# A change to a kernel

A Trainium2 kernel in Tile. Each change is traced through the code before it is run; then its result is given, and at the end why.

## The inputs

From the reference program:

~~~python
D_MODEL = 1024
BATCH = 1
SEQ = 512
DEPTH = 1
GLA_HEADS = 4
GLA_DK = 128
GLA_DV = 256
GLA_GATE_RANK = 16
GLA_GATE_NORM = 16.0
GLA_CHUNK = 64
SWA_HEADS = 16
SWA_KV_HEADS = 4
SWA_HEAD_DIM = 64
SWA_WINDOW = 128
SWA_BLOCK = 128
ROPE_THETA = 500000.0
ROPE_DIM = SWA_HEAD_DIM // 4
PEER_HEADS = 8
PEER_NKEYS = 128
PEER_EXPERTS = PEER_NKEYS * PEER_NKEYS
PEER_QDIM = 256
PEER_TOPK = 16
PEER_TOKEN_BLOCK = 128
NORM_EPS = 1e-6
GLA_KW = GLA_HEADS * GLA_DK
GLA_VW = GLA_HEADS * GLA_DV
SWA_QW = SWA_HEADS * SWA_HEAD_DIM
SWA_KVW = SWA_KV_HEADS * SWA_HEAD_DIM
IN_SPLITS = (GLA_KW, GLA_KW, GLA_VW, GLA_VW, GLA_GATE_RANK, SWA_QW, SWA_KVW, SWA_KVW, D_MODEL, D_MODEL)
IN_WIDTH = sum(IN_SPLITS)
IN_SPLIT_POINTS = tuple(int(v) for v in np.cumsum(IN_SPLITS)[:-1])
kernel_name = 'hybrid_gla_swa_sink_peer'
_drawn_inputs = setup_inputs
def setup_inputs(seed: int = 0) -> dict:
    key = jax.random.key(seed)
    ks = jax.random.split(key, 17)
    f32 = jnp.float32
    nrm = lambda k, shape, scale: jax.random.normal(k, shape, f32) * scale
    return {
        'x': nrm(ks[0], (BATCH, SEQ, D_MODEL), 1.0),
        'norm_mix_g': 1.0 + nrm(ks[1], (DEPTH, D_MODEL), 0.02),
        'w_in': nrm(ks[2], (DEPTH, D_MODEL, IN_WIDTH), D_MODEL ** -0.5),
        'w_gk2': nrm(ks[3], (DEPTH, GLA_GATE_RANK, GLA_KW), GLA_GATE_RANK ** -0.5),
        'b_gk': nrm(ks[4], (DEPTH, GLA_KW), 0.1),
        'gla_norm_g': 1.0 + nrm(ks[5], (DEPTH, GLA_DV), 0.02),
        'q_norm_g': 1.0 + nrm(ks[6], (DEPTH, SWA_HEAD_DIM), 0.02),
        'k_norm_g': 1.0 + nrm(ks[7], (DEPTH, SWA_HEAD_DIM), 0.02),
        'attn_sinks': nrm(ks[8], (DEPTH, SWA_HEADS), 0.1),
        'w_branch_a': nrm(ks[9], (DEPTH, GLA_VW, D_MODEL), GLA_VW ** -0.5),
        'w_branch_b': nrm(ks[10], (DEPTH, SWA_QW, D_MODEL), SWA_QW ** -0.5),
        'w_out': nrm(ks[11], (DEPTH, D_MODEL, D_MODEL), D_MODEL ** -0.5),
        'norm_ffn_g': 1.0 + nrm(ks[12], (DEPTH, D_MODEL), 0.02),
        'w_peer_q': nrm(ks[13], (DEPTH, D_MODEL, PEER_HEADS * PEER_QDIM), D_MODEL ** -0.5),
        'peer_sub_keys': nrm(ks[14], (DEPTH, PEER_HEADS, 2, PEER_NKEYS, PEER_QDIM // 2), (PEER_QDIM // 2) ** -0.5),
        'peer_u': nrm(ks[15], (DEPTH, PEER_EXPERTS, D_MODEL), D_MODEL ** -0.5),
        'peer_v': nrm(ks[16], (DEPTH, PEER_EXPERTS, D_MODEL), D_MODEL ** -0.5),
    }
def setup_inputs(seed=0):
    import zlib
    import numpy as np
    out = dict(_drawn_inputs(seed))
    spreads = {}
    factors = {'norm_mix_g': 3.965,
     'b_gk': 4.169,
     'gla_norm_g': 8.0,
     'q_norm_g': 8.0,
     'k_norm_g': 8.0,
     'attn_sinks': 8.0,
     'norm_ffn_g': 8.0,
     'w_peer_q': 3.943,
     'peer_sub_keys': 3.952,
     'peer_u': 4.374,
     'peer_v': 3.92}
    for name, (base, spread) in spreads.items():
        noise = np.random.default_rng([zlib.crc32(name.encode()), seed]).standard_normal(out[name].shape)
        drawn = base * np.exp(spread * noise) if base else spread * noise
        out[name] = __import__('jax').numpy.asarray(drawn.astype(out[name].dtype))
    for name, factor in factors.items():
        out[name] = (out[name] * factor).astype(out[name].dtype)
    return out
~~~

## The kernel

This version passes the check below. Parts that the changes do not touch are left out, as marked.

~~~python
from contextlib import ExitStack
import numpy as np
import concourse.bass as bass
import concourse.tile as tile
from concourse import mybir
from concourse._compat import with_exitstack
F32 = mybir.dt.float32
F32R = mybir.dt.float32r
BF = mybir.dt.bfloat16
I32 = mybir.dt.int32
U32 = mybir.dt.uint32
AF = mybir.ActivationFunctionType
OP = mybir.AluOpType
AX = mybir.AxisListType
PSUM = bass.MemoryType.PSUM
DRAM = bass.MemoryType.DRAM
D = 1024
T = 512
NT = 4
KB = 8
EPS = 1e-6
NEG = -1e30
SM = dict(gmix=(0, 8), gffn=(8, 16), glag=(16, 18), bgk=(18, 22), qg=(22, 86), kg=(86, 150),
          sink=(150, 166), cos=(166, 198), sin=(198, 230))
NSM = 230
WB = (2, 3)
NGA = 6
NXU = 6
XNB = {0: (0, 1, 2, 3), 1: (4, 5), 2: (6, 7)}
RS = (2, 2, 3, 4, 5, 5, 5, 6, 6, 7, 8, 9, 9, 9, 11, 11, 11, 11, 12, 12, 12, 14, 14, 14, 15, 16)
DVELO = 20
NWARM = 11
POOLLO = 6
DS = (1, 3, 5, 7, 9, 11, 13, 16)
LO = ((0, 2, 16, 0), (2, 2, 8, 32), (4, 4, 4, 48), (8, 8, 1, 64))
GH = [[f"gk{h}", f"gq{h}", f"gv{h}", f"gv{h}"] for h in range(4)]
UNITS = (["skv"] * 4 + ["glr"] + ["sq"] * 8 + ["gr"] * 8 + ["gb"] * 8
         + GH[0] + GH[1] + ["wb"] * WB[0] + GH[2] + ["wb"] * (WB[1] - WB[0]) + GH[3] + ["wb"] * (8 - WB[1])
         + ["ga"] * NGA + ["wa", "ga"] * (8 - NGA) + ["wa"] * NGA + ["wo"] * 8 + ["wpq"] * 16)
NB = 128
N0 = 88
NRP = 10
NOO = 4
AHEAD = 3
LEAD = 17
TAIL = 5
SLACK = 3.0
DUTY = 0.97
LAND = 14.0
POOLQ = 9.0
GL = 6
HD = (3, 2, 2, 3, 2, 2, 2, 0, 0)
XG = 24
XR = 128 // XG
XS = -(-128 // XR)
XP_ = XG * XR
TG = 128 + XG
TB = 128 - XG
TD = T - TG
CT, CL = 32, 8
NGR = (TD - 128) // 4
NCT = (TD - 128 - CL) // CT
GA, GB = NCT * 4 * CT, (1 + 128 // CL) * 4 * CL
GO = GA + 4 * CL
assert NCT * CT + CL == TD - 128
CQ = CT // 4
PIECES = [(0, GA, 0, NCT * CT, CT), (GA, GA + GB, NCT * CT, TD, CL)] if CL < CT else [(0, GA + GB, 0, TD, CT)]
PHASES = [(0, N0), (N0, N0 + 20), (N0 + 20, NB)]
KEEP = N0 // 2 - NRP
VORD = [[*range(2 * KEEP, N0), *range(2 * KEEP)] if lo == 0 else [*range(lo, hi)] for lo, hi in PHASES]
QORD = [b // 4 for o in VORD for b in o[::4]]
DENSE = [(kind, b) for (lo, hi), o in zip(PHASES, VORD) for kind in "UV" for b in (range(lo, hi) if kind == "U" else o)]
assert KEEP % 2 == 0 and N0 % 4 == 0
@with_exitstack
def tile_block(ctx, tc, xT, wst, smalls, wgk2, keysT, uT, vv, uv_rows, out):
    nc = tc.nc
    ctx.enter_context(tc.manual_schedule())
    P = ctx.enter_context(tc.tile_pool(name="keep", bufs=1, side="left"))
    PS = ctx.enter_context(tc.tile_pool(name="psum", bufs=1, space=PSUM))
    sF = ctx.enter_context(ExitStack())
    F = sF.enter_context(tc.tile_pool(name="front", bufs=1, side="right"))
    xt = F.tile([128, KB, T], F32, name="xt", tag="gr")
    sm = P.tile([128, NSM], F32, name="sm")
    nc.sync.dma_start(sm, smalls)
    def S(n):
        return sm[:, SM[n][0]:SM[n][1]]
    ones = F.tile([128, 128], F32, name="ones")
    nc.vector.memset(ones, 1.0)
    eps = P.tile([128, 1], F32, name="eps")
    nc.vector.memset(eps, EPS)
    jp = F.tile([128, 128], I32, name="jp")
    nc.gpsimd.iota(jp, pattern=[[1, 128]], base=0, channel_multiplier=-1)
    ident = P.tile([128, 128], F32, name="ident")
    nc.vector.tensor_scalar(ident, jp, 0.0, None, op0=OP.is_equal)
    DR = ctx.enter_context(tc.tile_pool(name="scratch", bufs=1, space=DRAM))
    g3 = DR.tile([NB // 4 * 128 * 512, 1], F32, name="g3")
    zero = F.tile([128, 128], F32, name="zero")
    nc.gpsimd.memset(zero, 0.0)
    zq = [0]
    def zero_fill():
        if zq[0] < 16:
            nc.sync.dma_start(g3.rearrange("(n p a b) c -> n p a (b c)", n=16, p=128, b=128)[zq[0]],
                              zero[:, None, :].to_broadcast([128, 8, 128]))
            zq[0] += 1
    class Stream:
        def __init__(self, nraw, nsp, ahead):
            self.src, self.raw, self.hi, self.sp = [], {}, {}, {}
            self.nraw, self.nsp, self.ahead = nraw, nsp, ahead
            self.nd = self.nh = self.ns = 0
            self.lo_eng = lambda u: nc.gpsimd
            self.defer, self.goal, self.more = False, 0, 0
        def tile(self, tag, dt, u, n):
            k = u - len(UNITS)
            if k >= 0 and k % (n + 1) == n:
                return Dn.tile([128, 1024], dt, name=f"{tag}{u}", tag=tag + "x", bufs=1)
            return P.tile([128, 1024], dt, name=f"{tag}{u}", tag=tag, bufs=n)
        def dmas(self, n):
            while self.nd < min(n, len(self.src)):
                r = self.tile("raw", F32, self.nd, self.nraw)
                if self.nd:
                    nc.sync.dma_start(r, self.src[self.nd])
                self.raw[self.nd] = r
                self.nd += 1
        def first(self, u, j):
            if j == 0:
                self.hi[u] = self.tile("whi", F32R, u, self.nsp)
                self.sp[u] = (self.hi[u], P.tile([128, 1024], F32R, name=f"wlo{u}", tag="wlo", bufs=self.nsp))
                self.nh = self.ns = u + 1
            hi, lo = [x[:, j * 512:(j + 1) * 512] for x in self.sp[u]]
            r = self.raw[u][:, j * 512:(j + 1) * 512]
            nc.scalar.copy(hi, r)
            nc.vector.tensor_tensor(lo, r, hi.bitcast(F32), OP.subtract)
        def his(self, n):
            while self.nh < min(n, len(self.src)):
                u = self.nh
                self.dmas(u + 1)
                hi = self.tile("whi", F32R, u, self.nsp)
                nc.scalar.copy(hi, self.raw[u])
                self.hi[u] = hi
                self.nh += 1
        def splits(self, n):
            while self.ns < min(n, len(self.src)):
                u = self.ns
                self.his(u + 1)
                r, hi = self.raw.pop(u), self.hi.pop(u)
                lo = P.tile([128, 1024], F32R, name=f"wlo{u}", tag="wlo", bufs=self.nsp)
                self.lo_eng(u).tensor_tensor(lo, r, hi.bitcast(F32), OP.subtract)
                self.sp[u] = (hi, lo)
                self.ns += 1
        def get(self, u):
            self.dmas(u + self.nraw + 1)
            self.goal = u + 1 + self.ahead
            self.splits(u + 1 if self.defer else self.goal)
            if self.more:
                self.his(self.goal + self.more)
            self.dmas(u + self.nraw + self.more + 1)
            return self.sp.pop(u)
# ... lines 158 to 172 left out
    warm = PS.tile([128, 128], F32, name="warm", tag="S2")
# ... lines 174 to 176 left out
    def unit(name):
        assert UNITS[pos[0]] == name, (UNITS[pos[0]], name, pos[0])
        pos[0] += 1
        return st.get(pos[0] - 1)
    mi, nm = [0], [4]
    def mbank(shape=None, dt=F32):
        mi[0] += 1
        return PS.tile(shape or [128, 512], dt, name=f"mm{mi[0]}", tag=f"M{mi[0] % nm[0]}")
    ones_acc = {}
    def split(hi_ap, lo_ap, src, lo_eng=None, hi_eng=None):
        (hi_eng or nc.scalar.copy)(hi_ap, src)
        (lo_eng or nc.gpsimd).tensor_tensor(lo_ap, src, hi_ap.bitcast(F32), OP.subtract)
    def proj(w, act, n=T, c0=0, bank=None, each=None):
# ... lines 190 to 194 left out
        for kb in range(KB):
            for i, (a, b) in enumerate(((whi, ahi), (whi, alo), (wlo, ahi))):
                nc.tensor.matmul(ps[:, :n], a[:, kb, :], b[:, kb, c0:c0 + n],
                                 start=(kb == 0 and i == 0), stop=(kb == KB - 1 and i == 2))
# ... lines 199 to 201 left out
    def tproj(w, act, banks, kb0, kk, N, first, last, each=None):
# ... lines 203 to 205 left out
        for k in range(kk):
            kb = kb0 + k
            for t in range(NT):
                if each is not None:
                    each()
                for i, (a, b) in enumerate(((ahi, whi), (alo, whi), (ahi, wlo))):
                    nc.tensor.matmul(banks[t], a[:, kb, t * 128:(t + 1) * 128], b[:, k, :],
                                     start=(first and k == 0 and i == 0),
                                     stop=(last and k == kk - 1 and i == 2))
    def tables(n):
        nc.scalar.preload_act_table_set(n)
    def newton(r, src, sc, m):
        nc.vector.tensor_scalar(m, src, sc, EPS, OP.mult, OP.add)
        nc.vector.tensor_tensor(m, m, r, OP.mult)
        nc.vector.tensor_tensor(m, m, r, OP.mult)
        nc.vector.tensor_scalar(m, m, -0.5, 1.5, OP.mult, OP.add)
        nc.vector.tensor_tensor(r, r, m, OP.mult)
    LNEXP = "natural_log_exp_and_others"
    hhi = P.tile([128, KB, T], F32R, name="hhi", tag="hhi")
    hlo = P.tile([128, KB, T], F32R, name="hlo", tag="hlo")
    sW = ctx.enter_context(ExitStack())
    W = sW.enter_context(tc.tile_pool(name="swa", bufs=1, side="left"))
    Bt = F.tile([128, 4, T], F32, name="Bt", tag="Bt")
# ... lines 229 to 239 left out
    rb = F.tile([128, T], F32, name="rb", tag="rb")
    rt = F.tile([128, 4, NT], F32, name="rt")[:, 0:2]
    def x_norm():
        for kb in range(KB):
            s = W.tile([128, T], F32, name="xsq", tag="t2", bufs=6)
# ... lines 245 to 252 left out
        ssq = PS.tile([128, 512], F32, name="ssq", tag="O")
        sst = PS.tile([128, 512], F32, name="sst", tag="PT")
# ... lines 255 to 257 left out
        for r, p, m in ((rt[:, 0], sst[:, 0:NT], rt[:, 1]), (rb, ssq, Bt[:, 1])):
            nc.scalar.activation(r, p, AF.Ln, bias=eps, scale=1.0 / D)
            nc.scalar.activation(r, r, AF.Exp, scale=-0.5)
            newton(r, p, 1.0 / D, m)
        yield
    H = (hhi, hlo)
    mcur = W.tile([128, 128], U32, name="mcur")
    nc.vector.tensor_scalar(mcur, jp, 0.0, None, op0=OP.is_le)
    mprev = W.tile([128, 128], U32, name="mprev")
    nc.vector.tensor_scalar(mprev, jp, 0.0, None, op0=OP.is_gt)
    fcur = W.tile([128, 128], F32, name="fcur")
    nc.vector.tensor_scalar(fcur, jp, 0.0, None, op0=OP.is_ge)
    fprev = W.tile([128, 128], F32, name="fprev")
    nc.vector.tensor_scalar(fprev, jp, 0.0, None, op0=OP.is_lt)
    mbd = F.tile([128, 128], U32, name="mbd")
    nc.vector.tensor_scalar(mbd, jp, 0.0, None, op0=OP.is_ge)
    nc.vector.memset(mbd[0:64, 64:128], 0)
    qg8 = W.tile([128, 64], F32, name="qg8")
    nc.vector.tensor_scalar(qg8, S("qg"), 0.125, None, op0=OP.mult)
    kgq = W.tile([128, 64], F32, name="kgq")
    nc.vector.tensor_copy(kgq[:, 0:16], S("kg")[:, 0:16])
    nc.vector.tensor_tensor(kgq[:, 16:], S("kg")[:, 16:], qg8[:, 16:], OP.mult)
    nsink = W.tile([128, 16], F32, name="nsink")
# ... lines 281 to 283 left out
    qrot = W.tile([128, 4, NT, 8], F32, name="qrot")
# ... lines 285 to 287 left out
    sq = F.tile([128, NT, 1024], F32, name="sqraw", tag="gb")
    sk = W.tile([128, NT, 256], F32, name="skraw")
    sv = W.tile([128, NT, 256], F32, name="sv")
    qT = F.tile([128, KB, T], F32, name="qT", tag="A16")
    kT = W.tile([128, 2, T], F32, name="kT")
    def heads_norm(raw, nt, t, g):
        nh = 8 // nt
        s = W.tile([128, T], F32, name="hsq", tag="t2", bufs=6)
        r3 = raw.rearrange("p t (h d) -> p (t h) d", d=64)
        r4 = raw.rearrange("p t (h d) -> p t h d", d=64)
        nc.scalar.activation(s.rearrange("p (t x) -> p t x", t=nt), raw, AF.Square)
        ss = W.tile([128, 8], F32, name="hss", tag="hss", bufs=4)
        nc.vector.tensor_reduce(ss, s.rearrange("p (h d) -> p h d", d=64), AX.X, OP.add)
        s1 = W.tile([128, 2, 8], F32, name="hsr", tag="hsr", bufs=4)
        rr, m_ = s1[:, 0], s1[:, 1]
        nc.scalar.activation(rr, ss, AF.Ln, bias=eps, scale=1.0 / 64)
        nc.scalar.activation(rr, rr, AF.Exp, scale=-0.5)
        newton(rr, ss, 1.0 / 64, m_)
        nc.vector.tensor_tensor(r3, r3, rr[:, :, None].to_broadcast([128, 8, 64]), OP.mult)
        nc.vector.tensor_tensor(r3, r3, g[:, None, :].to_broadcast([128, 8, 64]), OP.mult)
        rotate(r4, [x[:, t:t + nt] for x in (cos, sin, cos, sin)], nt, nh)
    def rotate(r4, tabs, nt, nh):
        x1, x2 = r4[:, :, :, 0:8], r4[:, :, :, 8:16]
        tm = [W.tile([128, NT, 8, 8], F32, name=f"rp{i}", tag="rp", bufs=4)[:, 0:nt, 0:nh] for i in range(4)]
        for i, x in enumerate((x1, x2, x2, x1)):
            nc.vector.tensor_tensor(tm[i], x, tabs[i][:, :, None, :].to_broadcast([128, nt, nh, 8]), OP.mult)
        nc.vector.tensor_tensor(x1, tm[0], tm[1], OP.subtract)
        nc.vector.tensor_tensor(x2, tm[2], tm[3], OP.add)
    def transpose_to(dst, srcs, tag):
        p = PS.tile([128, 512], F32, name="tp", tag=tag)
        for i, s in enumerate(srcs):
            nc.tensor.transpose(p[:, i * 128:(i + 1) * 128], s, ident)
        nc.scalar.copy(dst, p[:, :len(srcs) * 128].rearrange("p (a b) -> p a b", b=128))
    def q_prep(c):
        def tr(t):
            transpose_to(qT[:, 4 * c:4 * c + 4, t * 128:(t + 1) * 128],
                         [sq[:, t, (4 * c + i) * 128:(4 * c + i + 1) * 128] for i in range(4)], "PT" if t % 2 else "O")
        raw = sq[:, :, c * 512:(c + 1) * 512]
        r4 = raw.rearrange("p t (h d) -> p t h d", d=64)
        ss = W.tile([128, NT, 8], F32, name="qss", tag="qss", bufs=3)
        rr = W.tile([128, NT * 8], F32, name="qsr", tag="qss", bufs=3)
        m_ = W.tile([128, NT * 8], F32, name="qsm", tag="qss", bufs=3)
        for t in range(NT):
            s = W.tile([128, T], F32, name="hsq", tag="t2", bufs=6)
# ... lines 332 to 336 left out
        nc.scalar.activation(rr, sf, AF.Ln, bias=eps, scale=1.0 / 64)
        nc.scalar.activation(rr, rr, AF.Exp, scale=-0.5)
        yield 3
        newton(rr, sf, 1.0 / 64, m_)
        for t in range(0, NT, 2):
            nc.vector.tensor_tensor(r4[:, t:t + 2], r4[:, t:t + 2], rr[:, 8 * t:8 * t + 16].rearrange(
                "p (t h) -> p t h", h=8)[:, :, :, None].to_broadcast([128, 2, 8, 64]), OP.mult)
        yield 4
        rotate(r4, [qrot[:, i] for i in range(4)], NT, 8)
        yield 9
        for t in range(NT):
# ... lines 348 to 351 left out
        def tr(t):
            transpose_to(kT[:, :, t * 128:(t + 1) * 128],
                         [sk[:, t, i * 128:(i + 1) * 128] for i in range(2)], "PT" if t % 2 else "O")
# ... lines 355 to 364 left out
    obh = F.tile([128, KB, T], F32R, name="obh", tag="obh")
    obl = F.tile([128, KB, T], F32R, name="obl", tag="obl")
    F.tile([128, 8], F32, name="fpad")
    def fillers():
        while fill:
            fill.pop(0)()
        st.splits(st.goal)
        st.dmas(st.goal + st.nraw - st.ahead)
    def swa():
        st_ = {}
        def a(i):
            t, kvb, hf = i // 4, (i // 2) % 2, i % 2
            sp = PS.tile([128, 2, 2, 256], F32, name="sp", tag="S2")
# ... lines 378 to 387 left out
            m = W.tile([128, 4, 128], F32, name="sm_", tag="t2", bufs=6)
# ... lines 389 to 397 left out
            stt = W.tile([128, 5, 4], F32, name="stt", tag="stt", bufs=4)
# ... lines 399 to 402 left out
            p = W.tile([128, 4, 128], F32, name="p_", tag="t2", bufs=6)
            for j in range(4):
                nc.scalar.activation(p[:, j], m[:, j], AF.Exp, bias=nm[:, j:j + 1], accum_out=den[:, j:j + 1])
            nc.scalar.activation(es, es, AF.Exp)
            nc.vector.tensor_tensor(den, den, es, OP.add)
            nc.vector.reciprocal(den, den)
            nc.gpsimd.tensor_tensor(p, p, den[:, :, None].to_broadcast([128, 4, 128]), OP.mult)
            st_[i] = p
        def b(i):
            t = i // 4
            p = st_[i]
            pt = PS.tile([128, 4, 128], F32, name="pt", tag="PT")
            for j in range(4):
                nc.tensor.transpose(pt[:, j], p[:, j], ident)
            pc = W.tile([128, 4, 128], F32, name="pc", tag="pc", bufs=2)
            nc.vector.tensor_tensor(pc, pt, fcur[:, None, :].to_broadcast([128, 4, 128]), OP.mult)
            pp = None
            if t:
                pp = W.tile([128, 4, 128], F32, name="pp", tag="pp", bufs=2)
                nc.vector.tensor_tensor(pp, pt, fprev[:, None, :].to_broadcast([128, 4, 128]), OP.mult)
            st_[i] = (pc, pp)
        def c(i):
            t, kvb, hf = i // 4, (i // 2) % 2, i % 2
            pc, pp = st_.pop(i)
            o = PS.tile([128, 2, 128], F32, name="o_", tag="M3" if i % 2 else "O")
            for q, pr in enumerate((pc, pp)[:1 + min(t, 1)]):
                for ab in range(2):
                    kv = kvb * 2 + ab
                    nc.tensor.matmul(o[64 * ab:64 * ab + 64], sv[:, t - q, kv * 64:kv * 64 + 64],
                                     pr[:, 2 * ab:2 * ab + 2, :], start=q == 0, stop=q == min(t, 1))
            return o
        def d(i, o):
            t, kvb, hf = i // 4, (i // 2) % 2, i % 2
            bs = slice(kvb * 4 + hf * 2, kvb * 4 + hf * 2 + 2)
            ts = slice(t * 128, t * 128 + 128)
            split(obh[:, bs, ts], obl[:, bs, ts], o, lo_eng=nc.vector)
# ... lines 439 to 454 left out
    def step(n=1):
        for _ in range(n):
            while side:
                try:
                    next(side[0])
                    break
                except StopIteration:
                    side.pop(0)
    def flush():
        while side:
            step()
    wait = [0]
    def tick():
        wait[0] -= 1
        while wait[0] <= 0 and side:
            try:
                wait[0] += next(side[0]) or 4
            except StopIteration:
                side.pop(0)
        wait[0] = max(wait[0], 0)
    side.append(x_norm())
    def evac(dst, src, t, dve=None):
        if t % 2 if dve is None else dve:
            nc.vector.tensor_scalar(dst, src, rt[:, 0, t:t + 1], None, op0=OP.mult)
        else:
            nc.scalar.activation(dst, src, AF.Copy, scale=rt[:, 0, t:t + 1])
# ... lines 481 to 489 left out
    ps = proj(w, H, bank=PS.tile([128, 2, 512], F32, name="glrp", tag="S2")[:, 0], each=tick)
    glr = W.tile([16, T], F32, name="glr")
    nc.scalar.copy(glr, ps[0:16, :])
    nc.vector.tensor_tensor(glr, glr, rb[0:16, :], OP.mult)
    wg2 = W.tile([16, T], F32, name="wg2")
    nc.sync.dma_start(wg2, wgk2)
    zm = W.tile([128, T], F32, name="zm")
    nc.gpsimd.memset(zm, 1.0)
    nc.gpsimd.memset(zm.rearrange("p (c s) -> p c s", s=64)[:, :, 0:1], 0.0)
    def decay():
        for h in range(4):
            z = PS.tile([128, T], F32, name="z", tag="PT" if h % 2 else "O")
            nc.tensor.matmul(z, wg2[:, h * 128:(h + 1) * 128], glr, start=True, stop=True)
            az = W.tile([128, T], F32, name="az", tag="t2", bufs=6)
            nc.scalar.activation(az, z, AF.Abs, bias=S("bgk")[:, h:h + 1])
            nc.scalar.activation(az, az, AF.Exp, scale=-1.0)
            nc.scalar.activation(az, az, AF.Ln, bias=1.0)
            mz = W.tile([128, T], F32, name="mz", tag="t2", bufs=6)
# ... lines 508 to 520 left out
    gr = F.tile([128, KB, T], F32, name="gr", tag="gr")
    NR = 3
    late, fill = [], []
    def gr_act(d):
        fill.append(lambda: nc.scalar.activation(gb[:, d], gr[:, d], AF.Tanh, scale=0.5))
        late.append(d)
    def gr_late():
        while fill:
            fill.pop(0)()
        while late:
            d = late.pop(0)
            nc.vector.scalar_tensor_tensor(gr[:, d], gb[:, d], 1.0, gr[:, d], OP.add, OP.mult)
    for d in range(8):
        w = unit("gr")
        if d == NR:
            flush()
            gb = F.tile([128, KB, T], F32, name="gb", tag="gb")
# ... lines 538 to 562 left out
    G = sG.enter_context(tc.tile_pool(name="gla", bufs=1, side="right"))
    oT = F.tile([128, 8, T], F32, name="oT", tag="A16")
    am = []
    for i in range(2):
        a_ = G.tile([128, NT, 128], F32, name=f"am{i}")
# ... lines 568 to 570 left out
    def rr_step(n=1):
        for _ in range(n):
            if side:
                g = side.pop(0)
                try:
                    next(g)
                    side.append(g)
                except StopIteration:
                    pass
    def mid():
        n = [0]
        def f():
            n[0] += 1
            if n[0] == 4:
                rr_step(1)
        return f
    def gla_units(h):
        for n in ("gk", "gq"):
            w = unit(f"{n}{h}")
            ps = proj(w, H)
            t_ = G.tile([128, T], F32, name=f"{n}{h}", tag=n, bufs=2)
# ... lines 592 to 595 left out
        v = G.tile([128, NT, 256], F32, name=f"v{h}", tag="v", bufs=2)
# ... lines 597 to 604 left out
    SC = 128 ** -0.5
    def gla(h):
        B = Bt[:, h]
# ... lines 608 to 610 left out
        qt = G.tile([128, T], F32, name="qt", tag="qt", bufs=1)
        kt = G.tile([128, T], F32, name="kt", tag="kt", bufs=1)
        tmp = lambda: G.tile([128, T], F32, name="gt", tag="gt", bufs=3)
        d1 = tmp()
        nc.vector.tensor_tensor(c8(d1), B8, B8[:, :, 32:33].to_broadcast([128, 8, 64]), OP.subtract)
        e = tmp()
        nc.scalar.activation(e, d1, AF.Exp, scale=1.0 / 16)
        nc.vector.scalar_tensor_tensor(qt, q, SC, e, OP.mult, OP.mult)
        e2 = tmp()
        nc.scalar.activation(e2, d1, AF.Exp, scale=-1.0 / 16)
        nc.gpsimd.tensor_tensor(kt, k, e2, OP.mult)
        d4 = tmp()
        nc.vector.tensor_tensor(c8(d4), B8[:, :, 63:64].to_broadcast([128, 8, 64]), B8, OP.subtract)
        e3 = tmp()
        nc.scalar.activation(e3, B, AF.Exp, scale=1.0 / 16)
        dd = G.tile([128, 8], F32, name="dd", tag="dd", bufs=2)
        nc.scalar.copy(dd, c8(e3)[:, :, 63])
        nc.vector.scalar_tensor_tensor(q, q, SC, e3, OP.mult, OP.mult)
        e4 = tmp()
        nc.scalar.activation(e4, d4, AF.Exp, scale=1.0 / 16)
        nc.gpsimd.tensor_tensor(k, k, e4, OP.mult)
        dt = G.tile([128, NT], F32, name="dt", tag="dt", bufs=2)
# ... lines 633 to 635 left out
        a = PS.tile([128, 2, NT, 128], F32, name="att", tag="S2")
# ... lines 637 to 642 left out
        A = am[h % 2]
# ... lines 644 to 650 left out
        kp = PS.tile([128, 3, 128], F32, name="kp", tag="PT")
        for t in range(3):
            nc.tensor.transpose(kp[:, t], k[:, t * 128:t * 128 + 128], ident)
        ke = G.tile([128, 3, 128], F32, name="ke", tag="ke", bufs=1)
        nc.scalar.copy(ke, kp)
        yield
        s = PS.tile([128, 4, 256], F32, name="st", tag="S2")
# ... lines 658 to 660 left out
        for t in range(3):
            n = G.tile([128, 256], F32, name="state", tag="state", bufs=3)
# ... lines 663 to 668 left out
        for eb in range(2):
            es = slice(eb * 128, eb * 128 + 128)
            o = PS.tile([128, T], F32, name="og", tag="PT" if eb else "O")
# ... lines 672 to 679 left out
        for eb in range(2):
            s_ = G.tile([128, T], F32, name="gsq", tag="gt", bufs=3)
# ... lines 682 to 685 left out
        ss = PS.tile([128, T], F32, name="gss", tag="PT" if h % 2 else "O")
        nc.tensor.matmul(ss, ones, sqs[0], start=True, stop=True)
        tables(LNEXP)
        r = G.tile([128, T], F32, name="grr", tag="gr_", bufs=1)
        nc.scalar.activation(r, ss, AF.Ln, bias=eps, scale=1.0 / 256)
        nc.scalar.activation(r, r, AF.Exp, scale=-0.5)
        newton(r, ss, 1.0 / 256, G.tile([128, T], F32, name="gl", tag="gt", bufs=3))
        for eb in range(2):
# ... lines 694 to 696 left out
    def wb_units(ds):
        for d in ds:
            w = unit("wb")
            ps = proj(w, (obh, obl), each=mid())
            nc.vector.scalar_tensor_tensor(gb[:, d], gb[:, d], 1.0, ps, OP.add, OP.mult)
            yield
# ... lines 703 to 721 left out
    gat = F.tile([128, 4, T], F32, name="gat", tag="Bt")
    def ga_unit(d):
        w = unit("ga")
        ps = proj(w, H, each=mid())
        gas[d] = gat[:, d] if d < 4 else gr[:, d - 4]
        nc.vector.tensor_tensor(gas[d], ps, rb, OP.mult)
    def ga_act(d):
        nc.scalar.activation(gas[d], gas[d], AF.Tanh, scale=0.5)
    oah = F.tile([128, KB, T], F32R, name="oah", tag="obh")
    oal = F.tile([128, KB, T], F32R, name="oal", tag="obl")
    def oa_split(d):
        nc.vector.scalar_tensor_tensor(oT[:, d], gr[:, d], 0.5, oT[:, d], OP.mult, OP.mult)
        split(oah[:, d], oal[:, d], oT[:, d], lo_eng=(nc.vector if d % 2 else nc.gpsimd))
# ... lines 735 to 747 left out
    M = sM.enter_context(tc.tile_pool(name="merge", bufs=1, side="right"))
    mh = P.tile([128, KB, T], F32R, name="mh", tag="hhi")
    ml = P.tile([128, KB, T], F32R, name="ml", tag="hlo")
    mrs = {}
    def wa_unit(d):
        w = unit("wa")
        ps = proj(w, (oah, oal))
        r = M.tile([128, T], F32, name="mr", tag="mr", bufs=8)
        nc.vector.scalar_tensor_tensor(r, gas.pop(d), 1.0, ps, OP.add, OP.mult)
        nc.vector.tensor_tensor(r, r, gb[:, d], OP.add)
        mrs[d] = r
# ... lines 759 to 767 left out
    x2 = F.tile([128, KB, T], F32, name="xt2", tag="gr")
    nc.sync.dma_start(x2, xT)
    sM.close()
    bt4 = F.tile([128, 4, T], F32, name="bt4", tag="Bt")
    x1 = F.tile([128, KB, T], F32, name="x1T", tag="A16")
    XP = ctx.enter_context(tc.tile_pool(name="xtok", bufs=1, side="left"))
    ssq = PS.tile([128, 512], F32, name="ssq2", tag="S2")
    xtok = XP.tile([128, D], F32, name="xtok")
    xtk2 = XP.tile([128, D], F32, name="xtk2", tag="xtk2")
    misc = XP.tile([128, 512], F32, name="misc")
    w3 = XP.tile([128, 128], F32, name="w3")
    x2d = DR.tile([XP_, D], F32, name="x2d")
    x1s = DR.tile([128, NT, D], F32, name="x1s")
    x1t = F.tile([128, NT, D], F32, name="x1t", tag="gb")
    sR = ctx.enter_context(ExitStack())
    RA = sR.enter_context(tc.tile_pool(name="work", bufs=1, side="left"))
    def slot(dt=F32, name="oo", n=1024):
        return RA.tile([128, n], dt, name=name, tag="oo", bufs=NOO)
# ... lines 786 to 789 left out
    xuh = F.tile([128, KB, T], F32R, name="xuh", tag="obh")
    xul = F.tile([128, KB, T], F32R, name="xul", tag="obl")
    def x1_tail(d):
        if d >= 6:
            nc.tensor.matmul(ssq, ones, sqs.pop(d), start=(d == 6), stop=(d == 7))
        p = PS.tile([128, NT, 128], F32, name="tp", tag="PT" if d % 2 else "O")
        for t in range(NT):
            nc.tensor.transpose(p[:, t], x1[:, d, t * 128:(t + 1) * 128], ident)
        return p
# ... lines 799 to 815 left out
    xh = P.tile([128, KB, T], F32R, name="xh", tag="hhi")
    xl = P.tile([128, KB, T], F32R, name="xl", tag="hlo")
    tables(LNEXP)
    rb = F.tile([128, T], F32, name="rb2", tag="rb")
    nc.scalar.activation(rb, ssq, AF.Ln, bias=eps, scale=1.0 / D)
    nc.scalar.activation(rb, rb, AF.Exp, scale=-0.5)
    newton(rb, ssq, 1.0 / D, misc)
    nc.scalar.copy(x1t[:, :, 7 * 128:], p)
    nc.sync.dma_start(x1s, x1t)
    xn0 = F.tile([128, KB, 256], F32, name="xn0", tag="gr")
    XN, XU = (xh, xl), (xuh, xul)
    qpt = [xtk2[:, 0:T], xtk2[:, T:], misc[:, 0:T]]
    hr, qps = {}, {}
    def xn_hi(kb):
        h = bt4[:, kb % 4]
        nc.vector.scalar_tensor_tensor(h, x1[:, kb], S("gffn")[:, kb:kb + 1], rb, OP.mult, OP.mult)
        nc.scalar.copy(xh[:, kb], h)
        hr[kb] = h
    def xn_lo(kb):
        (nc.gpsimd if kb > 3 else nc.vector).tensor_tensor(xl[:, kb], hr[kb], xh[:, kb].bitcast(F32), OP.subtract)
        h = hr.pop(kb)
        nc.scalar.copy(xn0[:, kb, 0:128], h[:, 0:128])
        nc.scalar.copy(xn0[:, kb, 128:128 + XP_].rearrange("p (r t) -> p r t", t=XG),
                       h[:, None, 128:TG].to_broadcast([128, XR, XG]))
    def xtok_fill(dst, c, n, hf):
        p = mbank()
        for i in range(4):
            nc.tensor.transpose(p[0:n, i * 128:(i + 1) * 128], xn0[:, hf * 4 + i, c:c + n], ident)
        nc.scalar.copy(dst[0:n, hf * 512:(hf + 1) * 512], p[0:n, :])
    gate = RA.tile([128, NT, 8, 16], F32, name="gate")
# ... lines 846 to 852 left out
    def top16(jobs):
        for v, ix, src, tmp in jobs:
            nc.vector.max(v[:, 0:8], src)
        for v, ix, src, tmp in jobs:
            nc.vector.max_index(ix[:, 0:8], v[:, 0:8], src)
        for v, ix, src, tmp in jobs:
            nc.vector.match_replace(tmp, v[:, 0:8], src, NEG)
        for v, ix, src, tmp in jobs:
            nc.vector.max(v[:, 8:16], tmp)
        for v, ix, src, tmp in jobs:
            nc.vector.max_index(ix[:, 8:16], v[:, 8:16], tmp)
    nm[0] = 2
    def scores(hp):
        qp = qps.pop(hp)
        sc = PS.tile([128, NT, 128], F32, name="sc", tag=("PT", "O", "M2", "M3")[hp % 4])
# ... lines 868 to 879 left out
    def cands(h):
        top16([(best[:, t, h], posu[:, t, h], cdt[h % 2][:, t], c2t[t]) for t in range(NT)])
    for hp in range(17):
# ... lines 883 to 895 left out
        if hp == 1:
# ... lines 897 to 899 left out
            rtk = RA.tile([128, NT], F32, name="rtk")
# ... lines 901 to 903 left out
        if hp == NXU - 1:
# ... lines 905 to 908 left out
            Dn = ctx.enter_context(tc.tile_pool(name="dense", bufs=1, side="right"))
            R = sR.enter_context(tc.tile_pool(name="route", bufs=1, side="left"))
            idf = R.tile([128, NT, 2, 16, 8], BF, name="idf")
            idd = R.tile([128, NT, 16, 8], BF, name="idd")
            iof = R.tile([128, 128], F32, name="iof")
            nc.gpsimd.iota(iof, pattern=[[1, 128]], base=0, channel_multiplier=0, allow_small_or_imprecise_dtypes=True)
            qb = Dn.tile([128, 4096], F32, name="qb", tag="gbuf", bufs=2)
# ... lines 916 to 919 left out
        if hp == 9:
            c16 = R.tile([128, 16, 8], BF, name="c16")
            clo = R.tile([128, 16, 8], BF, name="clo")
# ... lines 923 to 927 left out
    gd = DR.tile([NB // 4, 128, GO], F32, name="gd")
    hs = DR.tile([KEEP, 128, 2 * TD], F32, name="hs")
    eidx, eid2 = [misc[:, a:b].bitcast(I32) for a, b in ((0, 128), (384, 384 + XS))]
    wgt, hd, wgt2, hd2 = [misc[:, a:b] for a, b in ((128, 256), (256, 384), (384 + XS, 384 + 2 * XS),
                                                    (384 + 2 * XS, 384 + 3 * XS))]
    def tree(dst, m):
        for n in (1, 2, 4):
            nc.vector.tensor_tensor(m[:, 0::2 * n], m[:, 0::2 * n], m[:, n::2 * n], OP.add)
            if n < 4:
                yield
        nc.vector.tensor_tensor(dst, m[:, 0], m[:, 8], OP.add)
    pb = R.tile([128, 2, NT, 128], BF, name="pb")
    pbf = pb.rearrange("p s t x -> p s (t x)")
    def kh(v):
        return v.rearrange("p (t k h) -> p t k h", t=NT, h=8)
    def positions():
        pf = posu.rearrange("p t h k -> p (t h k)")
        sl = [slot(dt, "pt_") for dt in (F32, F32, U32)]
        i3, i1, q, q2, m = sl[0][:, 0:512], sl[0][:, 512:], sl[1][:, 0:512], sl[1][:, 512:], sl[2][:, 0:512]
        nc.vector.tensor_scalar(i3, pf, 64.0, 0.75, OP.is_ge, OP.mult)
        nc.vector.tensor_scalar(i1, pf, 32.0, None, OP.is_ge)
        nc.vector.scalar_tensor_tensor(q, pf, 48.0, i3, OP.is_ge, OP.add)
        yield
        nc.vector.scalar_tensor_tensor(q2, q, 0.5, i1, OP.mult, OP.add)
        nc.vector.tensor_scalar(m, q2, -8.0, 15.0, OP.mult, OP.add)
        nc.vector.tensor_tensor(m, m, pf, OP.bitwise_and)
        nc.vector.tensor_copy(kh(pbf[:, 1]), m.rearrange("p (t h k) -> p t k h", t=NT, h=8))
    def eq_mult(t, sd):
        eq = R.tile([128, 16, 128], BF, name="eq", tag="eq", bufs=1)
        e4 = eq.rearrange("p a (k h) -> p a k h", h=8)
        pk = pb[:, sd, t].rearrange("p (k h) -> p k h", h=8)
        nc.vector.tensor_tensor(e4, pk[:, None].to_broadcast([128, 16, 16, 8]),
                                (c16 if sd else clo)[:, :, None, :].to_broadcast([128, 16, 16, 8]),
                                OP.is_equal if sd else OP.is_ge)
        ix = idf[:, t, 1] if sd else idd[:, t]
        nc.vector.tensor_tensor(e4, e4, ix[:, :, None, :].to_broadcast([128, 16, 16, 8]), OP.mult)
        return eq
    def decode(t):
        ij = R.tile([128, 2, 128], F32, name="ij", tag="ij", bufs=2)
        for sd in range(2):
            eq = eq_mult(t, sd)
            yield
            yield from tree(ij[:, sd], eq)
        gf = gate[:, t].rearrange("p h k -> p k h")
        if t == 0:
            nc.vector.scalar_tensor_tensor(eidx, ij[:, 0], 128.0, ij[:, 1], OP.mult, OP.add)
            nc.vector.tensor_copy(wgt.rearrange("p (k h) -> p k h", h=8), gf)
            return
        if t == 3:
            nc.vector.tensor_copy(w3.rearrange("p (k h) -> p k h", h=8), gf)
            place(ij)
            return
        eg = R.tile([128, 2, 128], F32, name="eg", tag="eg")
        gk = eg[:, 1]
        nc.vector.tensor_copy(gk.rearrange("p (k h) -> p k h", h=8), gf)
        if t == 1:
            nc.vector.scalar_tensor_tensor(eg[:, 0].bitcast(I32), ij[:, 0], 128.0, ij[:, 1], OP.mult, OP.add)
            def copy(r):
                n = min(XS, 128 - r * XS)
                nc.sync.dma_start(misc[r * XG:(r + 1) * XG, 384:384 + 2 * XS].rearrange("p (s k) -> p s k", s=2)[:, :, 0:n],
                                  eg[0:XG, :, r * XS:r * XS + n])
            gout.extend([lambda r=r: copy(r) for r in range(XR)])
        yield
        p = PS.tile([128, 3, 128], F32, name="ijp", tag="PT")
        for i, s_ in enumerate((ij[:, 0], ij[:, 1], gk)):
            nc.tensor.transpose(p[:, i], s_, ident)
        ijg = R.tile([128, 3, 128], F32, name="ijg", tag="ijg", bufs=2)
        nc.scalar.copy(ijg, p)
        ijgs[t] = ijg
    addr = XP.tile([128, 128], I32, name="addr")
    scs, heads = [], [[] for _ in range(8)]
    def place(ij):
        r4 = R.tile([128, 128], I32, name="r4")
        tk = R.tile([128, 4], I32, name="tk")
        nc.gpsimd.iota(tk[:, 0:1], pattern=[[0, 1]], base=0, channel_multiplier=1)
        nc.vector.tensor_scalar(tk[:, 1:2], tk[:, 0:1], 128 - CL, None, OP.bitwise_and)
        tf = R.tile([128, 4], F32, name="tf")
        nc.vector.tensor_copy(tf[:, 0:2], tk[:, 0:2])
        nc.vector.scalar_tensor_tensor(tf[:, 2:3], tf[:, 1:2], 3.0, tf[:, 0:1], OP.mult, OP.add)
        nc.vector.tensor_copy(r4, ij[:, 0])
        nc.vector.tensor_scalar(r4, r4, 3, None, OP.bitwise_and)
        a = ij[:, 1]
        nc.vector.scalar_tensor_tensor(a, ij[:, 0], 32.0, a, OP.mult, OP.add)
        nc.vector.tensor_scalar(a, a, 512.0, tf[:, 2:3], OP.mult, OP.add)
        f = R.tile([128, 128], F32, name="pf")
        nc.vector.tensor_copy(f, r4)
        nc.vector.scalar_tensor_tensor(addr, f, CL - 16384.0, a, OP.mult, OP.add)
    def scatter(h, k):
        c = k * 8 + h
        nc.gpsimd.nop()
        i = nc.gpsimd.indirect_dma_start(
            out=g3, out_offset=bass.IndirectOffsetOnAxis(ap=addr[:, c:c + 1], axis=0), in_=w3[:, c:c + 1],
            in_offset=None, compute_op=OP.add).ins
        tc.declare_no_dep(i, group=f"head{h}", reason="a token's experts differ within a head")
        tc.add_to_no_dep_group(f"head{h}", i)
        heads[h].append(i)
        if h and k == 0:
            after(i, h - 1)
        pool[0] += 2.3
        xfer(0.33)
    def after(i, h):
        for o in heads[h]:
            tc.add_manual_dep(i, o.name, mybir.DependencyInfo(mybir.DependencyClass.Sync, mybir.DependencyReason.DATA),
                              reason="the same place can be another head's")
# ... lines 1032 to 1034 left out
    def xfer(us):
        dma[0] += us / DUTY
    def onehot(n):
        t, t0 = divmod(TG + 4 * n, 128)
        ijg = ijgs[t]
        o = slot(F32, "oh").rearrange("p (s k x) -> p s k x", s=2, k=4)
        nc.vector.tensor_tensor(o[:, 0], iof[:, None, :].to_broadcast([128, 4, 128]),
                                ijg[:, 1, t0:t0 + 4][:, :, None].to_broadcast([128, 4, 128]), OP.is_equal)
        for k in range(4):
            nc.vector.tensor_scalar(o[:, 1, k], iof, ijg[:, 0, t0 + k:t0 + k + 1], ijg[:, 2, t0 + k:t0 + k + 1],
                                    OP.is_equal, OP.mult)
        hot[n] = o
    def gmm(n):
# ... lines 1048 to 1050 left out
        if q == 0:
            gbs[c] = Dn.tile([128, 128, CT if c < NCT else CL], F32, name="gbuild", tag="gbuf", bufs=2)
        o = hot.pop(n)
        p = PS.tile([128, 4, 128], F32, name="gp", tag=("M2", "M3", "O")[n % 3])
# ... lines 1055 to 1057 left out
        if q == CQ - 1 or n == NGR - 1:
            g = gbs.pop(c).rearrange("p (q i) t -> p q (i t)", i=4)
            o0, o1 = c * 4 * CT, min((c + 1) * 4 * CT, GO)
            def put(x):
                nc.sync.dma_start(gd[x:x + 4, :, o0:o1].rearrange("q j x -> j q x"), g[:, x:x + 4])
                xfer(0.9)
            gout.extend([lambda x=x: put(x) for x in range(0, 32, 4)])
    def route():
        b32 = gate.rearrange("p t h k -> p (t h) k")
        for i in range(2):
            for sd in range(2):
# ... lines 1069 to 1072 left out
        un = gate[:, :, 0:NXU // 2]
        nc.vector.tensor_tensor(un, un, rtk[:, :, None, None].to_broadcast([128, NT, NXU // 2, 16]), OP.mult)
        mx = R.tile([128, 32], F32, name="gmax")
        nc.vector.tensor_copy(mx, b32[:, :, 0])
        nc.vector.tensor_tensor(b32, b32, mx[:, :, None].to_broadcast([128, 32, 16]), OP.subtract)
        nc.vector.tensor_copy(kh(pbf[:, 0]), posu.rearrange("p t h k -> p t k h"))
        pos_ = positions()
        next(pos_)
        dve[0] += 4.5
        yield
        next(pos_, None)
        dve[0] += 3.5
        yield
        d3 = decode(3)
        for i, c in enumerate((2.4, 0.9, 0.5, 2.7, 0.9, 0.5)):
            if i == 0:
                nc.scalar.activation(b32, b32, AF.Exp)
            next(d3)
            dve[0] += c
            yield
        ss = R.tile([128, 32], F32, name="gsum")
        nc.vector.tensor_reduce(ss, b32, AX.X, OP.add)
        nc.vector.reciprocal(ss, ss)
        nc.vector.tensor_tensor(b32, b32, ss[:, :, None].to_broadcast([128, 32, 16]), OP.mult)
        next(d3, None)
        dve[0] += 4.5
# ... lines 1099 to 1136 left out
    held, more = [False], []
    nxt, born, end, en = [], {}, [False], [0]
    sel = XP.tile([128, XG], F32, name="sel")
    nc.gpsimd.tensor_tensor(sel, ident[:, 0:XG], ident[:, XG:2 * XG], OP.add)
    for r in range(2, XR):
        nc.gpsimd.tensor_tensor(sel, sel, ident[:, r * XG:(r + 1) * XG], OP.add)
    nc.gpsimd.memset(misc[:, 384:384 + 2 * XS], 0.0)
    pend = []
    def gates():
        for h, w in pend:
            nc.scalar.activation(h, h, AF.Gelu)
            nc.scalar.activation(h, h, AF.Copy, scale=w)
        pend.clear()
    def gather():
        slots = [("v", s_) for s_ in range(128)] + [("y", s_) for s_ in range(XS)]
# ... lines 1152 to 1154 left out
        acc = {"v": XP.tile([128, D], F32, name="accv", tag="xtk2")}
        nc.sync.dma_start(acc["v"], x1s[:, 0])
        rows, grp, n = {}, None, 0
        def issue(k):
            nonlocal grp, n
            while not held[0] and n < min(n_, k + (3 if late[0] else 2) + 2 * end[0]):
                for i in range(min(2 if late[0] else 1, n_ - n)):
                    if late[0]:
                        if i == 0:
                            pool_, tag, k_ = (P, "hlo", 1) if end[0] and en[0] % 3 == 0 else (Dn, "gbuf", 2)
                            en[0] += end[0]
                            grp = pool_.tile([128, 2, 2 * D], F32, name="rows", tag=tag, bufs=k_)
                        rows[n] = grp[:, i]
                    else:
                        rows[n] = R.tile([128, 2 * D], F32, name="row", tag="er", bufs=2)
# ... lines 1170 to 1178 left out
        def product(k):
            if k == 112:
                xs_["y"] = Lt.tile([128, D], F32, name="xtk3")
# ... lines 1182 to 1191 left out
        def addition(k):
# ... lines 1193 to 1196 left out
            if kind == "y" and s_ == 0:
                acc["y"] = Lt.tile([128, D], F32, name="accy")
# ... lines 1199 to 1223 left out
    ring, gts, wrs, ws, accs = {}, {}, {}, {}, {}
    later, two = [], [None]
    def get(kind, b):
        assert DENSE[pos[0] - base] == (kind, b)
        pos[0] += 1
        xfer(1.27)
        return st.get(pos[0] - 1)
    def h_step(b, each=None):
        w = get("U", b)
        if LEAD <= b < N0 and b % 2 == 0:
            if b % 4 == 0 or two[0] is None:
                two[0] = PS.tile([128, 2, 512], F32, name="hp2", tag="S2")
            bank = two[0][:, b % 4 // 2]
        else:
            bank = PS.tile([128, 512], F32, name="hp", tag=f"M{(b // 2 if LEAD <= b < N0 else b) % 2}")
# ... lines 1239 to 1241 left out
        if b % 2 == 0:
            if spill:
                ring[p] = Dn.tile([128, 2, TD], F32, name="hw", tag="hw", bufs=2)
                Dn.tile([128, 8], F32, name="dpad", tag="dpad", bufs=1)
            else:
                ring[p] = Dn.tile([128, 2, TD], F32, name="ring", tag="ring", bufs=NRP)
# ... lines 1248 to 1256 left out
    def h_load(p):
        if p < KEEP:
            ring[p] = Dn.tile([128, 2, TD], F32, name="ring", tag="ring", bufs=NRP)
            nc.sync.dma_start(ring[p].rearrange("p i t -> p (i t)"), hs[p])
            xfer(0.9)
    def g_load(n, eng=nc.sync):
        q = QORD[n]
        g = Lt.tile([128, GA + GB], F32, name="gt", tag="gt", bufs=2)
        eng.dma_start(g[:, 0:GO], gd[q])
        i = eng.dma_start(g[:, GO:], g3.rearrange("(q p x) c -> q p (x c)", p=128, x=512)[q]).ins
        if n == 0:
            assert not scs
            after(i, 7)
        xfer(1.8)
        gts[q] = g
    def w_a(p):
        c0 = p % 2 * 2
        g, h = gts[p // 2], ring.pop(p)
        wr = Lt.tile([128, 2, TD], F32, name="wr", tag="wr", bufs=2)
        for x0, x1, t0, t1, ct in PIECES:
            nc.vector.tensor_tensor(wr[:, :, t0:t1].rearrange("p i (c t) -> p i c t", t=ct),
                                    h[:, :, t0:t1].rearrange("p i (c t) -> p i c t", t=ct),
                                    g[:, x0:x1].rearrange("p (c i t) -> p i c t", i=4, t=ct)[:, c0:c0 + 2], OP.mult)
        dve[0] += (4 * TD + 150 + 150 * len(PIECES)) / 960
        hi = Lt.tile([128, 2, TD], F32R, name="wh", tag="wh", bufs=3)
        nc.scalar.copy(hi, wr)
        wrs[p] = (wr, hi)
    def w_b(p):
        wr, hi = wrs.pop(p)
        lo = Lt.tile([128, 2, TD], F32R, name="wl", tag="wl", bufs=2)
        nc.vector.tensor_tensor(lo, wr, hi.bitcast(F32), OP.subtract)
        for i in range(2):
            ws[2 * p + i] = (hi[:, i], lo[:, i])
    def v_mm(c, b, w, first, last):
        vh_, vl_ = w
        hi, lo = ws[b]
        cs = slice(c * 128, (c + 1) * 128)
        for i, (v_, a) in enumerate(((vh_, hi), (vh_, lo), (vl_, hi))):
            nc.tensor.matmul(accs[c][:, 0:TD], v_[:, cs], a, start=(first and i == 0), stop=(last and i == 2))
    def v_step(b, first, last):
        w = get("V", b)
        for c in range(8) if first else range(7, -1, -1):
            v_mm(c, b, w, first, last)
        ws.pop(b)
        pe[0] += 24 * (TD / 2400 + 0.014)
    base = len(UNITS)
    def lo_eng(u):
        if u - base < POOLLO:
            return nc.gpsimd
        dve[0] += 1.142
        return nc.vector
# ... lines 1308 to 1311 left out
    def feed():
        due[0] += per[0]
        while due[0] >= 1:
            due[0] -= 1
            if next(r_, 0) == 0:
                per[0] = 0.5
                if gout:
                    gout.pop(0)()
    def pump():
        for x in (dve, dma, pool):
            x[0] = max(x[0], pe[0] - SLACK)
        for _ in range(2):
            if side and (early[0] or not held[0]) and max(dve[0], dma[0], pool[0] - (0 if late[0] else POOLQ)) < pe[0] + SLACK:
                if nxt and not late[0] and pe[0] < born[nxt[0]] + LAND:
                    break
                u = used[0]
                step()
                if used[0] > u:
                    break
    def sum_phase(ph):
        def add(c, src):
            nc.vector.tensor_tensor(yT[:, c], yT[:, c], src, OP.add)
            dve[0] += 0.47
        if ph:
            ev = Lt.tile([128, 2, TD], F32, name="ev", tag="wr", bufs=2)
# ... lines 1337 to 1345 left out
    def finish(c):
        z = yT[:, c]
        nc.vector.tensor_tensor(z, z, accs[c][:, 0:TD], OP.add)
        def tr():
            p = PS.tile([128, 4, 128], F32, name="yt", tag=BANKS[c])
# ... lines 1351 to 1363 left out
    BANKS = ("S2", "S2", "PT", "O", "M2", "M3", "M1", "M0")
    b_s = NB
    for ph, (b0, b1) in enumerate(PHASES):
        vo = VORD[ph]
        for b in range(b0, b1):
# ... lines 1369 to 1382 left out
            if b == N0 - TAIL - 1:
# ... lines 1384 to 1386 left out
                Lt = ctx.enter_context(tc.tile_pool(name="late", bufs=1, side="right"))
                yT = Lt.tile([128, 8, TD], F32, name="yT")
# ... lines 1389 to 1407 left out
        big = PS.tile([128, 2, 512], F32, name="oacc", tag="S2")
        for c, tg in enumerate(BANKS):
            accs[c] = big[:, c] if c < 2 else PS.tile([128, 512], F32, name="oa", tag=tg)
        last = b1 == NB
        end[0] = last
        for k in range(len(vo) - 2 if last else len(vo)):
# ... lines 1414 to 1427 left out
            if b == NB - 6:
                xr = P.tile([128, 4, D], F32, name="xr", tag="hhi")
                nc.sync.dma_start(xr[0:TB, 1], x1s[XG:, 1])
                nc.sync.dma_start(xr[0:XG, 0], x1s[0:XG, 1])
                nc.sync.dma_start(xr[:, 2:4], x1s[:, 2:4])
    wl_ = [get("V", NB - 2), get("V", NB - 1)]
# ... lines 1434 to 1444 left out
    for hf in range(2):
        ch = slice(hf * 512, (hf + 1) * 512)
        ps = PS.tile([128, 512], F32, name="xo", tag=f"M{1 - hf}")
        nc.tensor.matmul(ps[0:XG, :], sel[0:XP_, :], acc2[0][0:XP_, ch], start=True, stop=True)
        nc.vector.tensor_tensor(xr[0:XG, 0, ch], xr[0:XG, 0, ch], ps[0:XG, :], OP.add)
        nc.sync.dma_start(out[128:TG, ch], xr[0:XG, 0, ch])
def layout(inputs):
    f = np.float32
    A = {k: np.asarray(v) for k, v in inputs.items()}
# ... lines 1454 to 1463 left out
    def ws(w):
        n = w.shape[1] // 128
        return w.reshape(8, 128, n, 128).transpose(2, 1, 0, 3).reshape(n, 128, 1024)
    def tm(w, kk):
        n = w.shape[1]
        return w.reshape(8 // kk, kk, 128, n).transpose(0, 2, 1, 3).reshape(8 // kk, 128, kk * n)
# ... lines 1470 to 1490 left out
    U, V = A["peer_u"][0], A["peer_v"][0]
    C = np.ascontiguousarray
# ... lines 1493 to 1502 left out
def kernel(**inputs):
# ... lines 1504 to 1507 left out
    for name, a in layout(inputs).items():
        arrays[f"in_{name}_dram"] = a
        args.append(nc.dram_tensor(f"in_{name}_dram", a.shape, mybir.dt.from_np(a.dtype), kind="ExternalInput").ap())
    args.append(nc.dram_tensor("out_0_dram", (T, D), F32, kind="ExternalOutput").ap())
# ... lines 1512 to 1516 left out
~~~

## The check

Each version is built for the chip and then run in the instruction-level simulator with its race detector on. The run must end, and the outputs must be finite and agree with the reference within bounds. A version can fail by a data race, a semaphore race, a deadlock, NaN or inf, wrong values, a read of memory that it has not written, or a refusal by the build. The simulator fills memory that was never written with NaN and refuses most reads of bytes that still belong to an earlier tile. Tile gives a tile its slot at its first write; tiles of one tag take their slots in the order in which the code first writes them, while other ready work may be reordered; a deadlock over slots is found when the kernel is built. The race detector takes semaphore waits and drains, with what follows from them, as order. Queue order serves between TensorE's matmuls and transposes, except in the row-tile case below; on another engine it does not order a compute instruction's write after an earlier compute instruction's read, whatever the distance. It also counts as data races, when nothing orders them, two engines on one PSUM bank and 32-partition quadrant, reads included; two matmuls from different row tiles of one tiling mode into one bank and quadrant; and two Pool instructions in which different Q7 cores both read or both write the same 16 partitions, the cores being counted from each operand's start partition. A wait on an engine's compute instruction covers its earlier compute instructions. Most reads of SBUF or PSUM bytes last written under another tensor's name are refused, padding included.

## Change 1, to the kernel above

~~~diff
--- before.py
+++ after.py
@@ -39,25 +39,25 @@
          + ["ga"] * NGA + ["wa", "ga"] * (8 - NGA) + ["wa"] * NGA + ["wo"] * 8 + ["wpq"] * 16)
 NB = 128
 N0 = 88
-NRP = 10
+NRP = 8
 NOO = 4
 AHEAD = 3
 LEAD = 17
 TAIL = 5
 SLACK = 3.0
 DUTY = 0.97
-LAND = 14.0
+LAND = 10.0
 POOLQ = 9.0
 GL = 6
 HD = (3, 2, 2, 3, 2, 2, 2, 0, 0)
-XG = 24
+XG = 16
 XR = 128 // XG
 XS = -(-128 // XR)
 XP_ = XG * XR
 TG = 128 + XG
 TB = 128 - XG
 TD = T - TG
-CT, CL = 32, 8
+CT, CL = 32, 16
 NGR = (TD - 128) // 4
 NCT = (TD - 128 - CL) // CT
 GA, GB = NCT * 4 * CT, (1 + 128 // CL) * 4 * CL
@@ -1075,6 +1075,7 @@
         mx = R.tile([128, 32], F32, name="gmax")
         nc.vector.tensor_copy(mx, b32[:, :, 0])
         nc.vector.tensor_tensor(b32, b32, mx[:, :, None].to_broadcast([128, 32, 16]), OP.subtract)
+        nc.scalar.activation(b32, b32, AF.Exp)
         nc.vector.tensor_copy(kh(pbf[:, 0]), posu.rearrange("p t h k -> p t k h"))
         pos_ = positions()
         next(pos_)
@@ -1084,9 +1085,7 @@
         dve[0] += 3.5
         yield
         d3 = decode(3)
-        for i, c in enumerate((2.4, 0.9, 0.5, 2.7, 0.9, 0.5)):
-            if i == 0:
-                nc.scalar.activation(b32, b32, AF.Exp)
+        for c in (2.4, 0.9, 0.5, 2.7, 0.9, 0.5):
             next(d3)
             dve[0] += c
             yield
~~~

### Trace

1. The diff, in order.
   - `NRP` goes from 10 to 8. It sets the `ring` slots in `Dn`, and `KEEP = N0 // 2 - NRP`, hence `hs`, `VORD` and `QORD`.
   - `LAND` goes from 14.0 to 10.0, a pacing number in `pump`.
   - `XG` goes from 24 to 16, which moves `XR`, `XS`, `XP_`, `TG`, `TB`, `TD`, `sel`, `xn0`, `misc`, `xr` and `out[128:TG]`.
   - `CL` goes from 8 to 16, which moves `GB`, `GO`, `PIECES`, `place`, `gd` and `gt`.
   - In `route`, the Exp on `b32` moves ahead of the copy into `pbf[:, 0]`, and the loop loses its index.

2. Derived numbers. `XR` = 8, `XS` = 16, `XP_` = 128, `TG` = 144, `TB` = 112, `TD` = 368. `NGR` = 240/4 = 60 and `NCT` = (368-128-16)//32 = 7. The assert gives 7*32+16 = 240 = `TD-128`. `GA` = 896, `GB` = 9*64 = 576, `GO` = 960. `KEEP` = 36, even, so the last assert holds. `VORD[0]` starts at 72 and 72/4 = 18, so `QORD` stays on whole quads.

3. Does the dense gate layout still tile exactly? `onehot(0)` takes divmod(144,128) = (1,16), a middle n=28 takes divmod(256,128) = (2,0), and n=59 takes divmod(380,128) = (2,124). No group of four crosses a token tile. Chunk 7 holds n=56..59, four groups, which is 16 tokens = `CL`. Its `put` writes columns 896 to min(1024, 960) = 960, which is 64 = 4*16 per row, matching `(i t)`. `g_load` fills `g[:, 0:960]` from `gd` and `g[:, 960:1472]` from `g3`, 512 columns, equal to `x=512`. Every byte of `gt` is written. `PIECES` becomes 896 columns for tokens 0..224, and 576 columns for 224..368 as nine 16-token chunks of 64.

4. Does the scatter address agree? `tk[:, 1:2]` is p & 112. Then 3*(p & 112) + p = 64*(p>>4) + (p & 15), the chunk base plus token. Row bits add `f*(CL - 16384)`, where 16384 = 32*512 removes the surplus of `ij[:,0]*32*512`, leaving r*16. For p=127, r=3: 448+15+48 = 511, inside 512. The layout matches the `(c i t)` view of the second piece.

5. The replicated tokens. `xn0` is 256 wide and the second write is 128:256, filled by [128, 8, 16] from `h[:, 128:144]`: exact, with no slack and no overrun. `misc` columns end at 384+48 = 432, under 512. `copy(r)` for r=0 writes partitions 0..15 from columns 0..15; r=3 writes 48..63 from 48..63; r=7 writes 112..127 from 112..127. All 128 index rows get real values. The `sel` sum covers `ident` columns up to 128. The last matmul takes `sel[0:128]` and writes `ps[0:16]`. `xr[0:112, 1]` takes `x1s[16:, 1]`, also 112 rows. The inside of `gather` is partly left out. The printed slots run over `range(XS)`.

6. Widths in PSUM. `accs[c][:, 0:368]` is 1472 bytes, inside a 2 KiB bank, so the one-bank rule of the Trainium skill's "PSUM — Partial Sum Buffer" holds. In `finish` the transposes are left out. The token counts 112+128+128 = 368 are consistent.

7. Space. Each pair tile grows from 2880 to 2944 bytes. `ring` falls from 28800 to 23552, `hw` rises by 128, and `wr`/`wh`/`wl` rise by 7*64 = 448. `yT` rises by 256 and `gt` by 256. The right side shrinks by more than it grows. `gbuild` with CL=16 is 8 KiB inside the 16 KiB `gbuf` slot.

8. The moved Exp. After the `OP.subtract` on `b32`, ScalarE exponentiates it in place. Between the new place and the old one stand only the `pbf` copy, the `positions` work on `posu`, `pb` and `slot` tiles, and yields. None touches `gate`. `gsum` still reads after Exp, and `decode(3)` reads `gf` only after its six yields, once the normalisation is written. Tile tracks the read after write on `gate` across VectorE and ScalarE. The value is the same, and the index i is not needed by the printed loop.

9. The ring in phase 0. U steps spill pairs 0..35 to `hs` (36 rows), and pairs 36..43 take 8 ring slots. V begins at b=72, pair 36, whose `ring.pop` frees a slot for `h_load(0)`. That fits if the lookahead follows `NRP`. The calls are left out.

10. The ring in phases 1 and 2. `PHASES` gives 20 blocks, so 10 pairs, and `DENSE` puts all U units before V. Pairs 44..51 take the 8 slots at b=88..102. Pair 52 at b=104 and pair 53 at b=106 need slots of 44 and 45, freed by `w_a(44)` and `w_a(45)`. If `w_a` were issued only after the U loop, the first write of pair 52 would wait on a later instruction: deadlock at build.

11. Is `w_a` issued only after the U loop? `Lt` is opened at `b == N0 - TAIL - 1`, inside the U loop, six blocks from its end, and lines 1389 to 1407 after it are left out. `wr`, `wh` and `wl` live in `Lt` with 2, 3 and 2 buffers, enough to prepare pairs during the last `TAIL` = 5 blocks. If `w_a` and `w_b` alternate from b = b1-5 = 103, `w_a(44)` falls at 103 and `w_a(45)` at 105, each ahead of 104 and 106. That spacing is an inference; the printed lines neither prove nor refute it. This step stays open as the main risk.

12. `LAND` only moves the tracing of steps; the smaller `XS` leaves fewer y slots in `gather`. Data dependencies follow program order in Tile. `gout` gains three copies (8 against 5), and some of the places where the queue is drained are left out. The y slots follow 128 v slots, leaving ample room.

13. Weighing. Addresses, shapes, space and the moved Exp all close. The riskiest new access is the ring tile of pair 52 on eight slots. What would close it is an early `w_a` in the U tail, which opening `Lt` at `N0 - TAIL - 1` points to but no printed line confirms. No fault is established on the printed lines, so the forecast is a pass, with a deadlock over `ring` slots as the alternative.

Verdict before the run: it passes the check (chance of passing: 66 in 100).

### Result

The version deadlocked.

~~~text
DeadlockException: Deadlock detected!
Tile ring_14353 (needed by I-14354, InstActivation from kernel.py::1248) is waiting for a slot of tag 'ring' (without tag= or offset=, a tile's tag is its name) of pool 'dense' (bufs=8); all of that tag's slots are held by ring_13707, ring_13791, ring_13873, ring_13953, ring_14033, ring_14113, ring_14193, ring_14273.
Tile rows_14392 (needed by I-14395, InstDMACopy from kernel.py::1171) is waiting for a slot of tag 'gbuf' of pool 'dense' (bufs=2); all of that tag's slots are held by rows_14232, rows_14312.
Tile raw293_14508 (needed by I-14509, InstDMACopy from kernel.py::121) is waiting for a slot of tag 'raw' of pool 'keep' (bufs=3); all of that tag's slots are held by raw289_14326, raw290_14363, raw291_14413.
Tile hp_14415 (needed by I-14416, InstMatmult from kernel.py::197) is waiting for a slot of tag 'M0' of pool 'psum' (bufs=1); all of that tag's slots are held by hp_14328.
If the tiles on a line above must be live at the same time, raise bufs= for their tag or give some of them another tag.
  line 1511, in kernel: with tile.TileContext(nc) as tc:
~~~

## Trying a fix

Steps 10 and 11 name this fault. The `ring` tile that waits is pair 52's: `bufs=8`, eight slots held by pairs 44 to 51. `NRP = 8` set it off. The ten pairs of a 20-block phase, written before its V steps, all fit in ten slots, which `NRP` alone supplies.

~~~diff
--- before.py
+++ after.py
@@ -40,5 +40,5 @@
 NB = 128
 N0 = 88
-NRP = 8
+NRP = 10
 NOO = 4
 AHEAD = 3
~~~

Ten slots hold all pairs of either later phase. `KEEP` becomes 34 and `VORD[0]` starts at 68, still a whole quad, so both asserts hold. The other waits should clear with the `ring` wait. The main risk is space: with `TD = 368`, ten ring slots take 29440 bytes, and `ring`, `hw`, `wr`, `wh`, `wl`, `yT` and `gt` together need 1728 bytes more per partition than in the passing kernel. The deadlock may also hide a fault in the left-out gather lines. Chance of passing: 77 in 100.

The patched version passed the check.

The run confirms the cause: with `NRP = 10` the build orders everything and the check passes, though the patched version was not run on a chip. The space risk did not come true. The patch cures the fault and gives up the smaller ring; `XG`, `CL`, `LAND` and the moved Exp stay. Another place to mend is the phase length `N0 + 20` in `PHASES`; shorter phases with eight slots were not run.

## Why change 1 failed

The rule is the message's own: a tile waits while all of its tag's slots are held. That all U units of a phase come before its V units is from `DENSE`, and that a pair leaves the ring at `ring.pop(p)` in `w_a` is from the code. The calls of `w_a` are in left-out lines; that none frees a slot in time for pair 52 is inferred from the message, in which eight earlier `ring` tiles still hold all the slots. Before the change, ten slots met ten pairs exactly, so neither later phase needed a release inside its U loop.

On a chip. The build stops while the instructions are being ordered, so no program exists and nothing reaches a chip.

The trace in hindsight. Step 10 reached the right place and count. Step 11 went wrong. It supposed, from `TAIL`, that `w_a(44)` falls at b = 103, one block ahead of need. But `b == N0 - TAIL - 1` is printed only for the phase 0 opening of `Lt`; nothing printed puts a `w_a` call at `b1 - 5`. Step 13 then let that unproved spacing outweigh an overflow already counted.

`KEEP = N0 // 2 - NRP` adapts only phase 0 to a smaller ring, while the 20 in `N0 + 20` is a literal and does not shrink. Step 9 saw the first half of this and step 10 counted the second; no step set that count beside the old `NRP` of 10.

The derived numbers of step 2 hold, and the patched version keeps them except `KEEP` and the start of `VORD[0]`, which follow `NRP`.

To carry over. When a buffer count is lowered, compare it with the number of tiles produced before their first release in every phase, including phases whose length is a literal. If the old count equalled that number exactly, treat a release earlier in the order as unproved until a printed line places it.
